# Row-max stage of the attention softmax: statistics-column setup and the mask wait

A Trainium2 kernel in raw Bass, reviewed for correctness before it was run.

## The reference

~~~python
import math
import jax, jax.numpy as jnp
from jax import lax
import numpy as np
D_MODEL = 1024
BATCH = 1
SEQ = 512
DEPTH = 1
N_META = 16
BLOCK_Q = 128
RMS_EPS = 1e-6
MLA_HEADS = 16
MLA_Q_RANK = 256
MLA_KV_RANK = 128
MLA_NOPE_DIM = 64
MLA_ROPE_DIM = 32
MLA_V_DIM = 64
MLA_WIDTH = MLA_HEADS * MLA_V_DIM
MLA_SCALE = 1.0 / math.sqrt(MLA_NOPE_DIM + MLA_ROPE_DIM)
ROPE_THETA = 10000.0
FOX_HEADS = 16
FOX_HEAD_DIM = 64
FOX_WIDTH = FOX_HEADS * FOX_HEAD_DIM
FOX_SCALE = 1.0 / math.sqrt(FOX_HEAD_DIM)
IN_SPLITS = (MLA_Q_RANK, MLA_KV_RANK, MLA_ROPE_DIM, MLA_WIDTH,
             FOX_WIDTH, FOX_WIDTH, FOX_WIDTH, FOX_HEADS, FOX_WIDTH,
             D_MODEL, D_MODEL)
IN_WIDTH = sum(IN_SPLITS)
def rmsnorm(x, g):
    xf = x.astype(jnp.float32)
    y = xf * lax.rsqrt(jnp.mean(xf * xf, axis=-1, keepdims=True) + RMS_EPS)
    return (y * g.astype(jnp.float32)).astype(x.dtype)
def rope(x, pos):
    half = x.shape[-1] // 2
    inv_freq = ROPE_THETA ** (-jnp.arange(half, dtype=jnp.float32) / half)
    ang = pos.astype(jnp.float32)[:, None] * inv_freq[None, :]
    cos, sin = jnp.cos(ang), jnp.sin(ang)
    x1 = x[..., :half].astype(jnp.float32)
    x2 = x[..., half:].astype(jnp.float32)
    return jnp.concatenate([x1 * cos - x2 * sin, x1 * sin + x2 * cos], axis=-1).astype(x.dtype)
def causal_block_attention(q, k, v, scale, cum=None):
    B, H, L, _ = q.shape
    n_real = L - N_META
    nb = n_real // BLOCK_Q
    key_pos = jnp.arange(L)
    def attend(qb, qpos, cq=None):
        s = jnp.einsum('bhqd,bhkd->bhqk', qb, k, preferred_element_type=jnp.float32) * scale
        if cq is not None:
            s = s + (cq[..., :, None] - cum[:, :, None, :])
        s = jnp.where(key_pos[None, :] <= qpos[:, None], s, -jnp.inf)
        p = jax.nn.softmax(s, axis=-1)
        return jnp.einsum('bhqk,bhkd->bhqd', p.astype(v.dtype), v)
    out_meta = attend(q[:, :, :N_META], key_pos[:N_META],
                      None if cum is None else cum[:, :, :N_META])
    def to_blocks(a):
        a = a[:, :, N_META:]
        a = a.reshape((B, H, nb, BLOCK_Q) + a.shape[3:])
        return jnp.moveaxis(a, 2, 0)
    xs = (to_blocks(q), key_pos[N_META:].reshape(nb, BLOCK_Q))
    if cum is not None:
        xs = xs + (to_blocks(cum),)
    out_real = lax.map(lambda args: attend(*args), xs)
    out_real = jnp.moveaxis(out_real, 0, 2).reshape(B, H, n_real, v.shape[-1])
    return jnp.concatenate([out_meta, out_real], axis=2)
def first_inputs(seed: int = 0) -> dict:
    key = jax.random.key(seed)
    ks = jax.random.split(key, 13)
    f32 = jnp.float32
    def gain(k, n):
        return 1.0 + 0.1 * jax.random.normal(k, (DEPTH, n), f32)
    def dense(k, fan_in, fan_out):
        return jax.random.normal(k, (DEPTH, fan_in, fan_out), f32) * fan_in ** -0.5
    return {
        'x': jax.random.normal(ks[0], (BATCH, SEQ, D_MODEL), f32),
        'meta_tokens': jax.random.normal(ks[1], (N_META, D_MODEL), f32),
        'pre_norm_g': gain(ks[2], D_MODEL),
        'w_in': dense(ks[3], D_MODEL, IN_WIDTH),
        'fox_forget_b': jax.random.uniform(ks[4], (DEPTH, FOX_HEADS), f32, 1.0, 4.0),
        'mla_q_norm_g': gain(ks[5], MLA_Q_RANK),
        'mla_kv_norm_g': gain(ks[6], MLA_KV_RANK),
        'w_uq': dense(ks[7], MLA_Q_RANK, MLA_HEADS * (MLA_NOPE_DIM + MLA_ROPE_DIM)),
        'w_ukv': dense(ks[8], MLA_KV_RANK, MLA_HEADS * (MLA_NOPE_DIM + MLA_V_DIM)),
        'w_br_mla': dense(ks[9], MLA_WIDTH, D_MODEL),
        'w_br_fox': dense(ks[10], FOX_WIDTH, D_MODEL),
        'w_out': dense(ks[11], D_MODEL, D_MODEL),
        'post_norm_g': gain(ks[12], D_MODEL),
    }
def first_block(x, meta_tokens, pre_norm_g, w_in, fox_forget_b, mla_q_norm_g, mla_kv_norm_g,
              w_uq, w_ukv, w_br_mla, w_br_fox, w_out, post_norm_g):
    B, S, D = x.shape
    L = S + N_META
    pos = jnp.arange(L)
    h = jnp.concatenate([jnp.broadcast_to(meta_tokens[None].astype(x.dtype), (B, N_META, D)), x], axis=1)
    split_idx = np.cumsum(IN_SPLITS)[:-1].tolist()
    def fox_heads(t):
        return t.reshape(B, L, FOX_HEADS, FOX_HEAD_DIM).transpose(0, 2, 1, 3)
    for l in range(DEPTH):
        u = rmsnorm(h, pre_norm_g[l])
        proj = u @ w_in[l]
        (cq, ckv, k_pe_raw, z_mla, fq, fk, fv, f_logit, z_fox, gate_a, gate_b) = jnp.split(proj, split_idx, axis=-1)
        q = (rmsnorm(cq, mla_q_norm_g[l]) @ w_uq[l]).reshape(B, L, MLA_HEADS, MLA_NOPE_DIM + MLA_ROPE_DIM).transpose(0, 2, 1, 3)
        kv = (rmsnorm(ckv, mla_kv_norm_g[l]) @ w_ukv[l]).reshape(B, L, MLA_HEADS, MLA_NOPE_DIM + MLA_V_DIM).transpose(0, 2, 1, 3)
        q_nope, q_pe = q[..., :MLA_NOPE_DIM], q[..., MLA_NOPE_DIM:]
        k_nope, v_mla = kv[..., :MLA_NOPE_DIM], kv[..., MLA_NOPE_DIM:]
        k_pe = rope(k_pe_raw, pos)[:, None]
        q_m = jnp.concatenate([q_nope, rope(q_pe, pos)], axis=-1)
        k_m = jnp.concatenate([k_nope, jnp.broadcast_to(k_pe, (B, MLA_HEADS, L, MLA_ROPE_DIM))], axis=-1)
        o_mla = causal_block_attention(q_m, k_m, v_mla, MLA_SCALE)
        o_mla = o_mla.transpose(0, 2, 1, 3).reshape(B, L, MLA_WIDTH)
        y_mla = (o_mla * jax.nn.silu(z_mla)) @ w_br_mla[l]
        log_f = jax.nn.log_sigmoid((f_logit + fox_forget_b[l]).astype(jnp.float32)).transpose(0, 2, 1)
        cum = jnp.cumsum(log_f, axis=-1)
        o_fox = causal_block_attention(fox_heads(fq), fox_heads(fk), fox_heads(fv), FOX_SCALE, cum)
        o_fox = o_fox.transpose(0, 2, 1, 3).reshape(B, L, FOX_WIDTH)
        y_fox = (o_fox * jax.nn.silu(z_fox)) @ w_br_fox[l]
        mixed = (jax.nn.sigmoid(gate_a) * y_mla + jax.nn.sigmoid(gate_b) * y_fox) @ w_out[l]
        h = h + rmsnorm(mixed, post_norm_g[l])
    return h[:, N_META:]
DEPTH_2 = 2
EPS = 1e-6
CONV_WIDTH = 3
A_HEADS = 8
A_HEAD_DIM = 64
A_WIDTH = A_HEADS * A_HEAD_DIM
POOL_WINDOWS = (2, 4, 8, 16)
B_GROUPS = len(POOL_WINDOWS)
B_GROUP_DIM = 128
B_WIDTH = B_GROUPS * B_GROUP_DIM
EVEN_IN = 3 * A_WIDTH + B_WIDTH
EVEN_MIX = A_WIDTH + B_WIDTH
CHUNK = 128
C_HEADS = 8
C_HEAD_DIM = 128
C_WIDTH = C_HEADS * C_HEAD_DIM
D_FF = 2816
N_EVEN = (DEPTH_2 + 1) // 2
N_ODD = DEPTH_2 // 2
def rms_norm(x, g):
    x32 = x.astype(jnp.float32)
    y = x32 * lax.rsqrt(jnp.mean(x32 * x32, axis=-1, keepdims=True) + EPS)
    return y.astype(x.dtype) * g
def causal_dwconv3(x, w):
    s = x.shape[1]
    xp = jnp.pad(x, ((0, 0), (CONV_WIDTH - 1, 0), (0, 0)))
    y = xp[:, 0:s] * w[0]
    for k in range(1, CONV_WIDTH):
        y = y + xp[:, k:k + s] * w[k]
    return y
def short_gated_conv(gate_b, gate_c, val, conv_w):
    return gate_b * causal_dwconv3(gate_c * val, conv_w)
def multiscale_pool(z, w_pool, pool_scale):
    b, s, _ = z.shape
    z32 = z.astype(jnp.float32).reshape(b, s, B_GROUPS, B_GROUP_DIM)
    cs = jnp.cumsum(z32, axis=1)
    pos = jnp.arange(1, s + 1, dtype=jnp.float32)[None, :, None]
    outs = []
    for g, w in enumerate(POOL_WINDOWS):
        csg = cs[:, :, g]
        shifted = jnp.pad(csg, ((0, 0), (w, 0), (0, 0)))[:, :s]
        count = jnp.minimum(pos, jnp.float32(w))
        outs.append((csg - shifted) / count - z32[:, :, g])
    pooled = jnp.stack(outs, axis=2).astype(z.dtype)
    mixed = jnp.einsum('bsgc,gcd->bsgd', pooled, w_pool)
    return mixed.reshape(b, s, B_WIDTH) * pool_scale
def chunked_spatial_gating(u, v, sgu_norm, w_spatial, b_spatial):
    b, s, _ = u.shape
    n = s // CHUNK
    vn = rms_norm(v, sgu_norm).reshape(b, n, CHUNK, C_HEADS, C_HEAD_DIM)
    mask = jnp.tril(jnp.ones((CHUNK, CHUNK), dtype=w_spatial.dtype))
    ws = w_spatial * mask
    gate = jnp.einsum('hts,bnshc->bnthc', ws, vn) + b_spatial.T[None, None, :, :, None]
    return u * gate.reshape(b, s, C_WIDTH)
def gated_conv_ffn(x, w_gate, w_up, conv_w, conv_b, w_down):
    g = jnp.einsum('bsd,df->bsf', x, w_gate)
    g = causal_dwconv3(g, conv_w) + conv_b
    up = jnp.einsum('bsd,df->bsf', x, w_up)
    return jnp.einsum('bsf,fd->bsd', jax.nn.silu(g) * up, w_down)
def second_inputs(seed: int = 0) -> dict:
    key = jax.random.key(seed)
    ks = jax.random.split(key, 20)
    f32 = jnp.float32
    nrm = lambda k, shape, s: jax.random.normal(k, shape, f32) * s
    return {
        "x": nrm(ks[0], (BATCH, SEQ, D_MODEL), 1.0),
        "norm_mix": 1.0 + nrm(ks[1], (DEPTH_2, D_MODEL), 0.05),
        "norm_ffn": 1.0 + nrm(ks[2], (DEPTH_2, D_MODEL), 0.05),
        "final_norm": 1.0 + nrm(ks[3], (D_MODEL,), 0.05),
        "w_in_even": nrm(ks[4], (N_EVEN, D_MODEL, EVEN_IN), D_MODEL ** -0.5),
        "conv_a": nrm(ks[5], (N_EVEN, CONV_WIDTH, A_WIDTH), CONV_WIDTH ** -0.5),
        "w_pool": nrm(ks[6], (N_EVEN, B_GROUPS, B_GROUP_DIM, B_GROUP_DIM), B_GROUP_DIM ** -0.5),
        "pool_scale": 1.0 + nrm(ks[7], (N_EVEN, B_WIDTH), 0.1),
        "w_out_even": nrm(ks[8], (N_EVEN, EVEN_MIX, D_MODEL), EVEN_MIX ** -0.5),
        "w_in_odd": nrm(ks[9], (N_ODD, D_MODEL, 2 * C_WIDTH), D_MODEL ** -0.5),
        "sgu_norm": 1.0 + nrm(ks[10], (N_ODD, C_WIDTH), 0.05),
        "w_spatial": nrm(ks[11], (N_ODD, C_HEADS, CHUNK, CHUNK), CHUNK ** -0.5),
        "b_spatial": 1.0 + nrm(ks[12], (N_ODD, C_HEADS, CHUNK), 0.05),
        "w_out_odd": nrm(ks[13], (N_ODD, C_WIDTH, D_MODEL), C_WIDTH ** -0.5),
        "w_ffn_gate": nrm(ks[14], (DEPTH_2, D_MODEL, D_FF), D_MODEL ** -0.5),
        "w_ffn_up": nrm(ks[15], (DEPTH_2, D_MODEL, D_FF), D_MODEL ** -0.5),
        "conv_ffn": nrm(ks[16], (DEPTH_2, CONV_WIDTH, D_FF), CONV_WIDTH ** -0.5),
        "b_conv_ffn": nrm(ks[17], (DEPTH_2, D_FF), 0.02),
        "w_ffn_down": nrm(ks[18], (DEPTH_2, D_FF, D_MODEL), D_FF ** -0.5),
    }
def second_block(x, norm_mix, norm_ffn, final_norm, w_in_even, conv_a, w_pool, pool_scale,
              w_out_even, w_in_odd, sgu_norm, w_spatial, b_spatial, w_out_odd,
              w_ffn_gate, w_ffn_up, conv_ffn, b_conv_ffn, w_ffn_down):
    h = x
    for layer in range(DEPTH_2):
        xn = rms_norm(h, norm_mix[layer])
        if layer % 2 == 0:
            i = layer // 2
            proj = jnp.einsum('bsd,de->bse', xn, w_in_even[i])
            a_b = proj[..., 0:A_WIDTH]
            a_c = proj[..., A_WIDTH:2 * A_WIDTH]
            a_v = proj[..., 2 * A_WIDTH:3 * A_WIDTH]
            z_b = proj[..., 3 * A_WIDTH:]
            y_a = short_gated_conv(a_b, a_c, a_v, conv_a[i])
            y_b = multiscale_pool(z_b, w_pool[i], pool_scale[i])
            mix = jnp.concatenate([y_a, y_b], axis=-1)
            h = h + jnp.einsum('bse,ed->bsd', mix, w_out_even[i])
        else:
            i = layer // 2
            proj = jax.nn.gelu(jnp.einsum('bsd,de->bse', xn, w_in_odd[i]), approximate=False)
            u = proj[..., :C_WIDTH]
            v = proj[..., C_WIDTH:]
            mix = chunked_spatial_gating(u, v, sgu_norm[i], w_spatial[i], b_spatial[i])
            h = h + jnp.einsum('bse,ed->bsd', mix, w_out_odd[i])
        hn = rms_norm(h, norm_ffn[layer])
        h = h + gated_conv_ffn(hn, w_ffn_gate[layer], w_ffn_up[layer], conv_ffn[layer],
                               b_conv_ffn[layer], w_ffn_down[layer])
    return rms_norm(h, final_norm)
def setup_inputs(seed=0):
    out = dict(first_inputs(seed))
    for name, value in second_inputs(seed + 1).items():
        if name != "x":
            out[name + "_2"] = value
    return out
def reference(
    x, meta_tokens, pre_norm_g, w_in, fox_forget_b, mla_q_norm_g, mla_kv_norm_g, w_uq, w_ukv,
    w_br_mla, w_br_fox, w_out, post_norm_g, norm_mix_2, norm_ffn_2, final_norm_2, w_in_even_2,
    conv_a_2, w_pool_2, pool_scale_2, w_out_even_2, w_in_odd_2, sgu_norm_2, w_spatial_2,
    b_spatial_2, w_out_odd_2, w_ffn_gate_2, w_ffn_up_2, conv_ffn_2, b_conv_ffn_2, w_ffn_down_2,
):
    x = first_block(
        x, meta_tokens, pre_norm_g, w_in, fox_forget_b, mla_q_norm_g, mla_kv_norm_g, w_uq,
        w_ukv, w_br_mla, w_br_fox, w_out, post_norm_g,
    )
    return second_block(
        x, norm_mix_2, norm_ffn_2, final_norm_2, w_in_even_2, conv_a_2, w_pool_2, pool_scale_2,
        w_out_even_2, w_in_odd_2, sgu_norm_2, w_spatial_2, b_spatial_2, w_out_odd_2,
        w_ffn_gate_2, w_ffn_up_2, conv_ffn_2, b_conv_ffn_2, w_ffn_down_2,
    )
_drawn_inputs = setup_inputs
def setup_inputs(seed=0):
    import zlib
    import numpy as np
    out = dict(_drawn_inputs(seed))
    spreads = {}
    factors = {'sgu_norm_2': 4.754, 'b_spatial_2': 3.314, 'b_conv_ffn_2': 6.063}
    for name, (base, spread) in spreads.items():
        noise = np.random.default_rng([zlib.crc32(name.encode()), seed]).standard_normal(out[name].shape)
        drawn = base * np.exp(spread * noise) if base else spread * noise
        out[name] = __import__('jax').numpy.asarray(drawn.astype(out[name].dtype))
    for name, factor in factors.items():
        out[name] = (out[name] * factor).astype(out[name].dtype)
    return out
~~~

## The kernel before

This version passed the check below.

Parts that the change does not touch are left out, as marked.

~~~python
from contextlib import ExitStack
import math
import numpy as np
import concourse.bass as bass
from concourse import mybir
F32 = mybir.dt.float32
F32R = mybir.dt.float32r
ACT = mybir.ActivationFunctionType
ALU = mybir.AluOpType
AX = mybir.AxisListType
P = 128
D = 1024
KT = D // P
SEQ = 512
META = 16
LEN = SEQ + META
HALF = LEN // 2
NQ = SEQ // P
EPS = 1e-6
HEADS = 16
PAIRS = HEADS // 2
STEPS = 2 * PAIRS
NOPE, ROPE = 64, 32
HD = 64
Q_RANK, KV_RANK = 256, 128
MLA_SCALE = 1.0 / math.sqrt(NOPE + ROPE)
FOX_SCALE = 1.0 / math.sqrt(HD)
ROPE_THETA = 10000.0
MASKED = -1e30
W_CQ = 0
W_CKV = W_CQ + Q_RANK
W_KPE = W_CKV + KV_RANK
W_ZM = W_KPE + ROPE
W_FQ = W_ZM + D
W_FK = W_FQ + D
W_FV = W_FK + D
W_F = W_FV + D
W_ZF = W_F + HEADS
W_GA = W_ZF + D
W_GB = W_GA + D
GROUPS = 4
DFF = 2816
FT = DFF // P
DOWN = (8, 8, 6)
C_HEADS = 8
UNIT = KT * P
VEC_ROWS = (("pre_g", 8), ("q_g", 2), ("kv_g", 1), ("post_g", 8), ("mix_g", 16), ("ffn_g", 16),
            ("pool_scale", 4), ("sgu_g", 8), ("conv_a", 12))
FFN_ROWS = 4 * FT
B_S, B_T, B_O, B_META = 4, 6, 7, 3
V_META = 256
ARENA = 2 * 2 * 2 * SEQ + 2 * 2 * 2 * LEN + 4 * NQ * P + 2 * P + 4 * NQ * SEQ + 2 * SEQ + 4 * SEQ + 2 * LEN
# ... lines 53 to 59 left out
N_VEC = sum(r for _, r in VEC_ROWS)
# ... lines 61 to 83 left out
KINDS, FIRST = plan_units()
def hybrid_blocks_kernel(nc, a, rope_t, consts, out):
    forget_dram = nc.dram_tensor("forget_rows", [HEADS, 2, LEN], F32, kind="Internal").ap()
    with ExitStack() as ctx:
        def sb(name, shape, dt=F32):
            return ctx.enter_context(nc.sbuf_tensor(name, shape, dt))
        sems = {}
        def sem(name):
            if name not in sems:
                sems[name] = ctx.enter_context(nc.semaphore(name))
            return sems[name]
        ps = ctx.enter_context(nc.psum_tensor("ps", [P, 8 * 512], F32))
# ... lines 96 to 160 left out
        ssx, rsx = st[:, 0:5], st[:, 5:10]
        mx, neg, rs, ri = (st[:, 10 + 8 * j:18 + 8 * j] for j in range(4))
        rtok, sstok = st[:, 42:46], st[:, 46:50]
        ssv, rsv = st[:, 50:54], st[:, 54:58]
        ssv_part = st[:, 10:18]
        sd = st[:, 58:63]
        HI, LO = 0, 1
        PASSES = ((HI, HI), (HI, LO), (LO, HI))
# ... lines 169 to 258 left out
        PRO = FIRST["pro"]
# ... lines 260 to 299 left out
        N_VEC_DMA = 16 * (len(VEC_ROWS) + 4)
# ... lines 301 to 308 left out
        def act_prologue(act):
# ... lines 310 to 322 left out
            act.wait_ge(sem("mask_z"), 1)
            act.copy(mask_w[:, SEQ - P:SEQ], cst[:, 128:256]).then_inc(sem("cst_r"), 1)
            act.wait_ge(sem("meta_t"), 2)
            act.copy(u[:, :, HI, 0:META], mt).then_inc(sem("u_hi"), 1)
# ... lines 327 to 515 left out
        MIX = FIRST["mix"]
# ... lines 517 to 642 left out
                    ins = product(pe, bank(1), c, u_real, (k,), start=k == 0, stop=k == KT - 1)
                else:
                    banks = ((0, 3), (2, 1))[j - 1]
                    for n, (ws, ms) in enumerate(PASSES):
                        for half, b in enumerate(banks):
                            ins = pe.matmul(bank(b, 0, HALF), w_tile(c + j, ws, k),
                                            u[:, k, ms, half * HALF:(half + 1) * HALF],
                                            start=k == 0 and n == 0, stop=k == KT - 1 and n == 2,
                                            skip_group_check=True)
                if k == KT - 1:
                    ins.then_inc(sem("w_used"), 1)
            def part(b):
                for m in range(3 * b, 3 * b + 3):
                    feature(*divmod(m, KT))
            return [lambda b=b: part(b) for b in range(8)]
        def products_gates(pe):
            def part(b):
                j, q = divmod(b, 4)
                if q == 0:
                    w_ready(pe, MIX + j)
                if b == 0:
                    pe.wait_ge(sem("k_split"), STEPS)
                ins = product(pe, bank(j), MIX + j, u_real, (2 * q, 2 * q + 1), start=q == 0, stop=q == 3)
                if q == 3:
                    ins.then_inc(sem("w_used"), 1)
            return [lambda b=b: part(b) for b in range(8)]
        def fox_v_transposes(pe, s):
            pe.wait_ge(sem("v_copied"), s - PAIRS + 1)
            for t in range(NQ):
                pe.transpose(bank(2, t * P, (t + 1) * P), v_f[:, 0, META + t * P:META + (t + 1) * P], ident)
            pe.transpose(bank(B_META, V_META, V_META + P, rows=slice(0, META)), v_f[:, 0, 0:META], ident) \
                .then_inc(sem("v_transposed"), 1)
        def pe_step(pe, s, attn, gemm, par, c, kk=0, i=0):
            parts = [None] * 8
            if gemm == "gates":
                parts = products_gates(pe)
            elif gemm:
                parts = (products_mla if gemm == "mla" else products_fox)(pe, s, c, kk, i)
            pr = s - 1
            for b in range(8):
                if attn:
                    pe_scores(pe, pr, b, attn == "fox", 1 - par, i)
                if parts[b]:
                    parts[b]()
                if attn and b:
                    pe_transposes(pe, pr, b - 1)
            if attn:
                pe_values(pe, pr, 0, (0, 1))
                pe_transposes(pe, pr, 7)
                pe_transposes_meta(pe, pr)
                pe_values(pe, pr, 0, (2, 3))
            if gemm == "fox":
                fox_v_transposes(pe, s)
            if attn:
                pe_values(pe, pr, 1)
        def act_exp(act, pr, b, fox):
            act.wait_ge(sem("neg"), 8 * pr + b + 1)
            if not (isinstance(pr, int) and pr == 0 and b < 2):
                act.wait_ge(sem("transposed"), 8 * pr + b - 1)
            act.activation(prob[:, b % 2, 512 - n_real(b):LEN], ps[:, s_cols(b)], ACT.Exp, bias=neg[:, b:b + 1],
                           scale=FOX_SCALE if fox else MLA_SCALE, accum_out=rs[:, b:b + 1]) \
                .then_inc(sem("exped"), 1)
        def p_views(b):
            hh, i = divmod(b, NQ)
            src = bank(B_T, 0, (i + 1) * P).rearrange("p (j n) -> p j n", n=P)
            hi, lo = (p_t[:, hh, part * NQ:part * NQ + i + 1, i * P:(i + 1) * P] for part in range(2))
            return src, hi, lo
        def act_p(act, pr, b):
            act.wait_ge(sem("transposed"), 8 * pr + b + 1)
            if not (isinstance(pr, int) and pr == 0):
                act.wait_ge(sem("values"), pr)
            if isinstance(pr, int) and pr == 0 and b == NQ:
                act.wait_ge(sem("forget_out"), 16)
            src, hi, _ = p_views(b)
            act.copy(hi, src).then_inc(sem("p_hi"), 1)
        def act_z(act, tile, b, c, kk=0, i=0):
            act.wait_ge(sem("w_used"), num(c, i, kk) + 1)
            z = bank(b) if isinstance(tile, int) else bank(b).rearrange("p (a n) -> p a n", a=1)
            act.copy(big[:, idx(tile), :], z).then_inc(sem("z_read"), 1)
        def act_silu(act, tile, n):
            tiles = big[:, tile:tile + n, :] if isinstance(tile, int) else big[:, bass.ds(tile, n), :]
            act.activation(tiles, tiles, ACT.Silu).then_inc(sem("z_silu"), 1)
        def q_pieces(gemm, par, heads=(0, 1)):
            slot, out_ = 2 * par, []
            for hh in heads:
                if gemm == "mla":
                    out_ += [(bank(hh, rows=slice(0, NOPE)), q_t[0:NOPE, slot + hh], slice(0, SEQ)),
                             (rot[64:96, hh, :], q_t[64:96, slot + hh], slice(0, SEQ))]
                else:
                    out_.append((bank(1, rows=slice(64 * hh, 64 * hh + 64)), q_t[0:HD, slot + hh], slice(0, SEQ)))
            return out_
        def k_pieces(gemm, par):
            slot = 2 * par
            if gemm == "mla":
                parts = ((bank(2), slice(META, LEN)), (bank(B_META, 0, META), slice(0, META)))
            else:
                parts = ((bank(0, 0, HALF), slice(0, HALF)), (bank(3, 0, HALF), slice(HALF, LEN)))
            return [(src[64 * hh:64 * hh + 64], k_t[0:HD, slot + hh], cols) for src, cols in parts for hh in range(2)]
        def v_pieces(part, gemm):
            src = bank(1 if gemm == "mla" else 2).rearrange("p (n h d) -> p n h d", n=NQ, h=2)
            dst = v_t[:, part].rearrange("p n h (a d) -> p n (h a) d", a=2)[:, :, 0:4:3, :]
            out_ = [(src, dst)]
            for hh in range(2):
                out_.append((bank(B_META, V_META + 64 * hh, V_META + 64 * hh + 64, rows=slice(0, META)),
                             v_m[32 * hh:32 * hh + META, part, 64 * hh:64 * hh + 64]))
            return out_
        def old_scores_done(eng, s):
            if not (isinstance(s, int) and s < 2):
                eng.wait_ge(sem("scores"), 8 * s - 8)
        def act_q_mla(act, s, hh, par):
            act.wait_ge(sem("rotated"), 2 * s + 2 - hh)
            act.wait_ge(sem("q1_done" if hh else "q_done"), s + 1)
            old_scores_done(act, s)
            for src, dst, cols in q_pieces("mla", par, (hh,)):
                ins = act.copy(dst[:, HI, cols], src)
            ins.then_inc(sem("q1_hi" if hh else "q_hi"), 1)
        def act_q_fox(act, s, c, par, kk=0, i=0):
            act.wait_ge(sem("w_used"), num(c, i, kk) + 1)
            old_scores_done(act, s)
            for src, dst, cols in q_pieces("fox", par):
                ins = act.copy(dst[:, HI, cols], src)
            ins.then_inc(sem("q_hi"), 1)
        def act_k(act, s, c, gemm, par, kk=0, i=0):
            if gemm == "mla":
                act.wait_ge(sem("k_done"), s + 1)
            else:
                act.wait_ge(sem("w_used"), num(c + 1, i, kk) + 1)
            old_scores_done(act, s)
            for src, dst, cols in k_pieces(gemm, par):
                ins = act.copy(dst[:, HI, cols], src)
            ins.then_inc(sem("k_hi"), 1)
        def act_v_copy(act, s, c, kk=0, i=0):
            act.wait_ge(sem("w_used"), num(c + 2, i, kk) + 1)
            if isinstance(s, int) and s == PAIRS:
                act.wait_ge(sem("q_split"), PAIRS)
            else:
                act.wait_ge(sem("v_transposed"), s - PAIRS)
            act.copy(v_f[:, 0, 0:HALF], bank(2, 0, HALF))
            act.copy(v_f[:, 0, HALF:LEN], bank(1, 0, HALF)).then_inc(sem("v_copied"), 1)
        def act_v(act, s, c, gemm, kk=0, i=0):
            if isinstance(s, int) and s == 0:
                act.wait_ge(sem("pads"), 1)
            else:
                act.wait_ge(sem("values"), s)
            if gemm == "mla":
                act.wait_ge(sem("w_used"), num(c + 1, i, kk) + 1)
            else:
                act.wait_ge(sem("v_transposed"), s - PAIRS + 1)
            act.wait_ge(sem("k_split"), s + 1)
            for src, dst in v_pieces(HI, gemm):
                ins = act.copy(dst, src)
            ins.then_inc(sem("v_hi"), 1)
        def act_step(act, s, attn, gemm, par, c, kk=0, i=0, nxt=None):
            pr = s - 1
            for b in range(8):
                if attn:
                    act_exp(act, pr, b, attn == "fox")
                if gemm == "mla":
                    if b == 0:
                        w_hi(act, c + 1, i, kk, "qkv")
                    elif b == 2:
                        act_z(act, s, 0, c, kk, i)
                        w_hi(act, c + 2, i, kk, "full")
                elif gemm == "gates":
                    if b in (0, 5):
                        w_hi(act, MIX + (1 if b == 0 else 2))
                elif gemm == "fox":
                    if b in (0, 3):
                        w_hi(act, c + (1 if b == 0 else 2), i, kk, "full")
                    elif b == 6:
                        w_hi(act, nxt, i, kk, "full")
                if attn and b:
                    act_p(act, pr, b - 1)
                if gemm in ("mla", "fox") and b == (2 if gemm == "mla" else 5):
                    act_k(act, s, c, gemm, par, kk, i)
                if gemm == "mla" and b in (5, 6):
                    act_q_mla(act, s, 6 - b, par)
                elif gemm == "fox" and b == 3:
                    act_q_fox(act, s, c, par, kk, i)
            if gemm == "fox":
                act_v_copy(act, s, c, kk, i)
            if attn:
                act_p(act, pr, 7)
                act.wait_ge(sem("pm_transposed"), pr + 1)
                act.copy(p_m[0:48, HI, :], bank(B_S, rows=slice(0, 48))).then_inc(sem("pm_hi"), 1)
            if gemm == "gates":
                w_hi(act, MIX + 3)
            if gemm == "mla":
                if par:
                    act.wait_ge(sem("z_read"), 2 * s + 1)
                w_hi(act, nxt, i, kk, "full")
                act_z(act, s + PAIRS, 2, c + 2, kk, i)
                if par:
                    act_silu(act, s - 1, 2)
            if isinstance(s, int) and s == PAIRS:
                act.wait_ge(sem("z_read"), 2 * PAIRS)
                act_silu(act, PAIRS, PAIRS)
            if gemm in ("mla", "fox"):
                act_v(act, s, c, gemm, kk, i)
        def dve_max(dve, pr, b, fox):
            dve.wait_ge(sem("cst_r"), 1)
            dve.wait_ge(sem("scores"), 8 * pr + b + 1)
            s = ps[:, s_cols(b)]
            dve.tensor_tensor_reduce(out=s, in0=s, in1=mask_w[:, SEQ - n_real(b):LEN], scale=1.0, scalar=-3.0e38,
                                     op0=ALU.add, op1=ALU.max, accum_out=mx[:, b:b + 1]).then_inc(sem("maxed"), 1)
            dve.wait_ge(sem("maxed"), 8 * pr + b + 1)
            dve.tensor_scalar(neg[:, b:b + 1], mx[:, b:b + 1], -(FOX_SCALE if fox else MLA_SCALE), None, ALU.mult) \
                .then_inc(sem("neg"), 1)
        def dve_norm(dve, pr, b):
            hh, i = divmod(b, NQ)
            dve.wait_ge(sem("exped"), 8 * pr + b + 1)
            dve.reciprocal(ri[:, b:b + 1], rs[:, b:b + 1]).then_inc(sem("recip"), 1)
            dve.wait_ge(sem("recip"), 8 * pr + b + 1)
            if b == 0:
                dve.wait_ge(sem("pads"), 2)
                if not (isinstance(pr, int) and pr == 0):
                    dve.wait_ge(sem("pm_transposed"), pr)
            real = prob[:, b % 2, 512 - n_real(b):512]
            dve.tensor_scalar(prob_m[:, i, 32 * hh:32 * hh + META], prob[:, b % 2, 512:LEN], ri[:, b:b + 1], None,
                              ALU.mult)
            dve.tensor_scalar(real, real, ri[:, b:b + 1], None, ALU.mult).then_inc(sem("normed"), 1)
        def dve_p(dve, pr, b):
            dve.wait_ge(sem("p_hi"), 8 * pr + b + 1)
            src, hi, lo = p_views(b)
            dve.tensor_tensor(lo, src, hi, ALU.subtract).then_inc(sem("p_split"), 1)
        def dve_rotate(dve, s, hh):
            dve.wait_ge(sem("q1_done" if hh else "q_done"), s + 1)
            if isinstance(s, int) and s == 0:
                dve.wait_ge(sem("vec"), 1)
            else:
                dve.wait_ge(sem("q_split"), s)
            dve.tensor_tensor(rot[64:96, hh, :], bank(hh, rows=slice(64, 96)), rope_s[64:96, 0, META:LEN], ALU.mult)
            dve.tensor_tensor(rt[64:96, hh, :], bank(hh, rows=slice(96, 128)), rope_s[64:96, 1, META:LEN],
                              ALU.mult).then_inc(sem("rotating"), 1)
        def pool_rotate(pool, s):
            for n, hh in enumerate((1, 0)):
                if n == 0 and isinstance(s, int) and s == 0:
                    pool.wait_ge(sem("pads"), 2)
                else:
                    pool.wait_ge(sem("rotated"), 2 * s + n)
                pool.wait_ge(sem("rotating"), 2 * s + n + 1)
                pool.tensor_tensor(rot[64:96, hh, :], rot[64:96, hh, :], rt[64:96, hh, :], ALU.add) \
                    .then_inc(sem("rotated"), 1)
        def dve_q(dve, s, gemm, par, heads=(0, 1)):
            head_1 = heads == (1,)
            dve.wait_ge(sem("q1_hi" if head_1 else "q_hi"), s + 1)
            for src, dst, cols in q_pieces(gemm, par, heads):
                ins = dve.tensor_tensor(dst[:, LO, cols], src, dst[:, HI, cols], ALU.subtract)
            ins.then_inc(sem("q1_split" if head_1 else "q_split"), 1)
        def dve_k(dve, s, gemm, par):
            dve.wait_ge(sem("k_hi"), s + 1)
            for src, dst, cols in k_pieces(gemm, par):
                ins = dve.tensor_tensor(dst[:, LO, cols], src, dst[:, HI, cols], ALU.subtract)
            ins.then_inc(sem("k_split"), 1)
        def dve_v(dve, s, gemm):
            dve.wait_ge(sem("v_hi"), s + 1)
            for (src, dst), (_, hi) in zip(v_pieces(LO, gemm), v_pieces(HI, gemm)):
                ins = dve.tensor_tensor(dst, src, hi, ALU.subtract)
            ins.then_inc(sem("v_split"), 1)
        def dve_gate(dve, pr, silus=PAIRS // 2 + 1):
            dve.wait_ge(sem("values"), pr + 1)
            dve.wait_ge(sem("z_silu"), silus)
            z = big[:, idx(pr), :]
            o = bank(B_O) if isinstance(pr, int) else bank(B_O).rearrange("p (a n) -> p a n", a=1)
            dve.tensor_tensor(z, o, z, ALU.mult).then_inc(sem("gated"), 1)
        def dve_step(dve, s, attn, gemm, par, c, kk=0, i=0, nxt=None):
            pr = s - 1
            for b in range(8):
                if attn:
                    dve_max(dve, pr, b, attn == "fox")
                if attn and b == 0:
                    if not (isinstance(s, int) and s == 1):
                        if isinstance(s, int):
                            dve_gate(dve, s - 2, min((s - 2) // 2 + 1, PAIRS // 2 + 1))
                        else:
                            dve_gate(dve, s - 2, i if attn == "mla" else PAIRS // 2 + 1)
                    dve_v(dve, s - 1, attn)
                if gemm == "mla":
                    if b == 3:
                        dve_k(dve, s, gemm, par)
                    elif b in (4, 5):
                        dve_rotate(dve, s, 5 - b)
                    elif b >= 6:
                        dve_q(dve, s, gemm, par, (7 - b,))
                elif gemm == "fox":
                    if b == 4:
                        dve_q(dve, s, gemm, par)
                    elif b == 6:
                        dve_k(dve, s, gemm, par)
                if attn:
                    dve_norm(dve, pr, b)
                if gemm == "mla":
                    if b == 0:
                        w_lo(dve, c + 1, i, kk, "qkv")
                    elif b == 2:
                        w_lo(dve, c + 2, i, kk, "full")
                elif gemm == "gates":
                    if b in (0, 5):
                        w_lo(dve, MIX + (1 if b == 0 else 2))
                elif gemm == "fox":
                    if b in (0, 3):
                        w_lo(dve, c + (1 if b == 0 else 2), i, kk, "full")
                    elif b == 6:
                        w_lo(dve, nxt, i, kk, "full")
                if attn and b:
                    dve_p(dve, pr, b - 1)
            if attn:
                dve_p(dve, pr, 7)
                dve.wait_ge(sem("pm_hi"), pr + 1)
                dve.tensor_tensor(p_m[0:48, LO, :], bank(B_S, rows=slice(0, 48)), p_m[0:48, HI, :], ALU.subtract) \
                    .then_inc(sem("pm_split"), 1)
            if gemm == "mla":
                w_lo(dve, nxt, i, kk, "full")
            elif gemm == "gates":
                w_lo(dve, MIX + 3)
                dve_gate(dve, pr)
        def pool_rows(pool, g, par):
            pool.wait_ge(sem("scores"), 8 * (g + PAIRS - 1))
            slots = slice(2 * par, 2 * par + 2)
            if isinstance(g, int):
                pool.wait_ge(sem("rotated"), 2 * PAIRS)
                for n, (dst, value) in enumerate(((q_t[64:96, slots], 0.0), (k_t[64:96, slots], 0.0),
                                                  (k_t[96:97, slots, HI, :], 1.0), (k_t[96:97, slots, LO, :], 0.0),
                                                  (q_t[64:65, slots, HI, :], -1.0))):
                    pool.memset(dst.bitcast(F32), value).then_inc(sem("aug"), 1)
                    pool.wait_ge(sem("aug"), 5 * g + n + 1)
                pool.wait_ge(sem("forget_out"), 16)
            h0 = 2 * g
            cum = forget_dram[bass.ds(h0, 2)]
            pool.dma_start(q_t[96:97, slots].bitcast(F32), cum[:, :, META:LEN].rearrange("(a h) j n -> a h j n", a=1)) \
                .then_inc(sem(f"rows{par}"), 16)
            pool.dma_start(k_t[64:65, slots].bitcast(F32),
                           cum.rearrange("(a h) j n -> a h j n", a=1)) \
                .then_inc(sem(f"rows{par}"), 16)
        def pool_attention(pool):
            pool_rotate(pool, 0)
            pool.wait_ge(sem("forget_lo"), 1)
            pool.dma_start(forget_dram, forget_r.bitcast(F32)).then_inc(sem("forget_out"), 16)
            with pool.Fori(1, PAIRS) as s:
                pool_rotate(pool, s)
            pool_rows(pool, 0, 0)
            pool_rows(pool, 1, 1)
            with pool.Fori(1, PAIRS // 2) as g:
                pool_rows(pool, 2 * g, 0)
                pool_rows(pool, 2 * g + 1, 1)
        def steps(eng, step):
            c0, c8 = FIRST[("attn", 0)], FIRST[("attn", PAIRS)]
            step(0, None, "mla", 0, c0, 0, 0, c0 + 3)
            step(1, "mla", "mla", 1, c0 + 3, 0, 0, c0 + 6)
            with eng.Fori(1, PAIRS // 2) as i:
                for par in range(2):
                    c = c0 + 3 * par
                    step(2 * i + par, "mla", "mla", par, c, 6, i, c + 3)
            step(PAIRS, "mla", "fox", 0, c8, 0, 0, c8 + 3)
            step(PAIRS + 1, "fox", "fox", 1, c8 + 3, 0, 0, c8 + 6)
            with eng.Fori(1, PAIRS // 2) as i:
                for par in range(2):
                    c = c8 + 3 * par
                    step(2 * i + (PAIRS + par), "fox", "fox", par, c, 6, i, c + 3)
            step(STEPS, "fox", "gates", 0, None, 0, PAIRS // 2)
        def load_attention(sp):
            def mla(s, c, kk, i):
                at_ = (s * P, s * 192, s * 256)
                if not isinstance(s, int):
                    at_ = tuple(sp.snap(x) for x in at_)
                w_load(sp, c, panel(w_in, W_ZM + at_[0]), i, kk)
                uq, ukv = a["w_uq"][0], a["w_ukv"][0]
                w_load(sp, c + 1, [
                    (lambda r: r[:, 0:384].rearrange("p (k n) -> p k n", k=2),
                     uq[:, bass.ds(at_[1], 192)].rearrange("(k p) n -> p k n", p=P)),
                    (lambda r: r[:, 384:640], ukv[:, bass.ds(at_[2], 256)])], i, kk)
                w_load(sp, c + 2, panel(w_in, W_ZF + at_[0]), i, kk)
            def fox(g, c, kk, i):
                at_ = g * P if isinstance(g, int) else sp.snap(g * P)
                for j, col in enumerate((W_FQ, W_FK, W_FV)):
                    w_load(sp, c + j, panel(w_in, col + at_), i, kk)
            c0, c8 = FIRST[("attn", 0)], FIRST[("attn", PAIRS)]
            for kind, c in ((mla, c0), (fox, c8)):
                kind(0, c, 0, 0)
                kind(1, c + 3, 0, 0)
                with sp.Fori(1, PAIRS // 2) as i:
                    kind(2 * i, c, 6, i)
                    kind(2 * i + 1, c + 3, 6, i)
        def load_mix(sp):
            def body(n, first, last):
                for j, (w, col) in enumerate(((w_in, W_GA), (w_in, W_GB), (a["w_br_mla"][0], 0),
                                              (a["w_br_fox"][0], 0))):
                    w_load(sp, MIX + j, panel(w, col + n * P), n, 4)
            loop(sp, KT, body)
        def pe_mix(pe):
            pe.wait_ge(sem("gated"), STEPS)
            def body(n, first, last):
                for j in range(2 if first else 0, 4):
                    c = MIX + j
                    w_ready(pe, c, n, 4)
                    if not first:
                        pe.wait_ge(sem("sig"), 2 * n - 1 + j) if j < 2 else pe.wait_ge(sem("branch"), 2 * n - 3 + j)
                    if j < 2:
                        moving = u_real
                    else:
                        moving = lambda k, part, j=j: o_r[:, 8 * (j - 2) + k, part, :]
                    ready = (lambda k: pe.wait_ge(sem("o_lo"), 8 * (j - 2) + k + 1)) if first else None
                    product(pe, bank(j), c, moving, ready=ready).then_inc(sem("w_used"), 1)
# ... lines 1046 to 1098 left out
        NORMS = ("out", "e", "eo", "down0", "oo", "down1")
# ... lines 1100 to 1218 left out
        OUT = FIRST["out"]
# ... lines 1220 to 1305 left out
        EZ, EC, POOL = FIRST["even_z"], FIRST["even_c"], FIRST["pool"]
        CH = 4 * P
# ... lines 1308 to 1544 left out
        OV, OU = FIRST["odd_v"], FIRST["odd_u"]
# ... lines 1546 to 1609 left out
        V_CHUNKS = {4: (0,), 5: (1,), 6: (2,), 7: (3,), 8: (4, 5), 9: (6, 7)}
# ... lines 1611 to 1838 left out
_INS = ["x", "meta_tokens", "pre_norm_g", "w_in", "fox_forget_b", "mla_q_norm_g", "mla_kv_norm_g", "w_uq",
# ... lines 1840 to 1843 left out
def kernel(**inputs):
# ... lines 1845 to 1848 left out
    def declare(name, array):
        arrays[f"in_{name}_dram"] = array
        return nc.dram_tensor(f"in_{name}_dram", array.shape, mybir.dt.from_np(array.dtype),
# ... lines 1852 to 1856 left out
    out = nc.dram_tensor("out_dram", (1, SEQ, D), F32, kind="ExternalOutput").ap()
# ... lines 1858 to 1861 left out
~~~

## The change

The vector engine's row-max routine now waits for the causal mask once per step, at the first block. The mask is built once and the engine runs its blocks in order, so the other seven waits are redundant. The routine also clears each block's max column before the masked add-and-max reduction writes its result there. Each block's accumulator column then starts from a known value in every step.

~~~diff
--- before.py
+++ after.py
@@ -839,10 +839,12 @@
                 act_silu(act, PAIRS, PAIRS)
             if gemm in ("mla", "fox"):
                 act_v(act, s, c, gemm, kk, i)
         def dve_max(dve, pr, b, fox):
-            dve.wait_ge(sem("cst_r"), 1)
+            if b == 0:
+                dve.wait_ge(sem("cst_r"), 1)
             dve.wait_ge(sem("scores"), 8 * pr + b + 1)
+            dve.memset(mx[:, b:b + 1], 0.0)
             s = ps[:, s_cols(b)]
             dve.tensor_tensor_reduce(out=s, in0=s, in1=mask_w[:, SEQ - n_real(b):LEN], scale=1.0, scalar=-3.0e38,
                                      op0=ALU.add, op1=ALU.max, accum_out=mx[:, b:b + 1]).then_inc(sem("maxed"), 1)
             dve.wait_ge(sem("maxed"), 8 * pr + b + 1)
~~~

## The check

The check is the build for the chip, then a run in the instruction-level simulator with its race detector on. The run must end, and the outputs must be finite and agree with the reference within bounds. The ways it can end:

A. it passes
B. a data race: two accesses to the same memory (SBUF, PSUM or DRAM) that nothing orders, a PSUM bank conflict among them
C. a semaphore race: a wait that different increments can meet, or an increment or clear that is not ordered with a wait and can change what the wait sees
D. deadlock or hang: instructions wait on each other for ever, whether the build finds the cycle, the simulator stops, or the run times out
E. NaN or inf turns up in an output or on the way
F. wrong values: finite, but they differ from the reference by more than the check allows
G. a read of memory that was never written or still holds another tile's data, or an access out of bounds
H. the build refuses the kernel: no space, an operand or instruction that the hardware rules do not allow, or a check of the builder such as low-precision accumulation
I. the chip stops the program with an error

## The review, before the run

The change touches three things: the `cst_r` wait, the column `mx[:, b:b+1]`, and the order of DVE instructions inside `dve_max`.

**Mask wait.** `cst_r` is raised by the ScalarE copy into `mask_w` in `act_prologue`, and `dve_max` waits for the value 1. Every attention step on DVE runs `for b in range(8)`, so b = 0 always comes first. Blocks 1 to 7 follow on the same queue. Once DVE has seen `cst_r >= 1`, the write to `mask_w` is ordered before all later reads. This holds in the unrolled steps and in both `Fori` loops. Safe.

**Counts.** The memset carries no `then_inc`, so `maxed` still rises once per block. The wait `8 * pr + b + 1` still matches: 8 per step, with pr from 0 to 15. `neg`, `exped` and `scores` are unchanged. No new wait exists, so there is no new cycle and no ambiguous increment.

**Old reader of the column.** The previous step's `tensor_scalar(neg..., mx...)` reads `mx[:, b]` and raises `neg`. ScalarE waits for that in `act_exp` and raises `exped`. DVE waits for `exped` at `8 * pr + b + 1` in `dve_norm`, before the next step begins. The memset of step pr + 1 is therefore ordered after the read of step pr. Safe.

**The two writers of the column.** The code now reads:

`dve.memset(mx[:, b:b+1], 0.0)`
`dve.tensor_tensor_reduce(... accum_out=mx[:, b:b + 1]).then_inc(sem("maxed"), 1)`

Both write the same four bytes in every partition. The memset raises no semaphore, and no DVE wait stands between the two. The `scores` wait comes before the memset, and the `maxed` wait comes after the reduction. Only program order on one engine separates the writes.

The rest of the kernel does not treat program order as enough on DVE or GpSimd. In this routine, DVE waits for its own `maxed` before reading `mx`. `dve_norm` waits for its own `recip` before using `ri`. `pool_rows` has a same-engine write-after-write: it clears `q_t[64:96, slots]`, then writes -1 into `q_t[64:65, slots, HI, :]`. It raises and waits for `aug` after each memset rather than once at the end.

The Trainium skill's page "VectorE: DVE Perf Modes" says the drain between DVE instructions is not a visibility fence. Its measurement is of read-after-write, so it does not settle write-after-write alone. It also describes an instruction with an accumulator output as two instructions, the second writing the accumulator. A detector that orders same-engine accesses only through semaphores would report this pair at the first block, pr = 0, b = 0. One that accepts in-order writes would let it through.

**Numerics.** The reduction has its own seed, `scalar=-3.0e38`, and the earlier version passed without any clear, so `accum_out` replaces the column. If it did combine with zero, the shift would be max(0, m), which cancels in the softmax. Either reading gives finite and correct values. Should the memset land last, the shift is 0, and moderate scores still normalise correctly. Wrong values are an unlikely first symptom.

**Shapes and rules.** The memset is fp32, [128, 1], in SBUF on DVE, which is an ordinary operand. `mx` is `st[:, 10:18]`, so b = 0 to 7 stays inside it. `ssv_part` shares these columns, but the reduction already wrote the same bytes at this point, so that exposure is unchanged. PSUM accesses, including the in-place `out=s, in0=s`, keep their order.

The place that deserves the least trust is the unsynchronised pair of writes to `mx[:, b:b+1]`. The care taken over `aug` suggests that such a pair has to be separated by a semaphore.

Chances: A 0.31, B 0.60, C 0.01, D 0.01, E 0.01, F 0.03, G 0.01, H 0.01, I 0.01.

Forecast: B.

## The result

The version failed with a data race.

~~~text
RaceCondition: Single-core race (core 0)
WRITE(stats) without proper synchronization with prior op WRITE(stats) which is DVE instruction #73, but this WRITE is only synchronized with DVE instructions through #71.
Prior Instruction I-3793 : DVE Memset wait:S[scores]>=1 out=[dt.float32@stats_set+10:[[64, 128], [1, 1]]] mode=Const constant=0 
Current Instruction I-3794 : DVE TENSOR_TENSOR_REDUCE_ADD_MAX out=[dt.float32@ps_set+2432:[[4096, 128], [1, 144]], dt.float32@stats_set+10:[[64, 128], [1, 1]]] in=[dt.float32@ps_set+2432:[[4096, 128], [1, 144]], dt.float32@mask_w_set+384:[[528, 128], [1, 144]], -300000000000000000000000000000000000000, 1] isa_opcode=174 verify=True op_name=TENSOR_TENSOR_REDUCE_ADD_MAX rd1_en=True subdim=0 shape=CustomDveShape.TTSS imm2=0.0 row=1 perf_max=0 stateful=False 
~~~

## The repair

A later version passed the same check. Against the failing version:

~~~diff
--- before.py
+++ after.py
@@ -837,19 +837,19 @@
             if isinstance(s, int) and s == PAIRS:
                 act.wait_ge(sem("z_read"), 2 * PAIRS)
                 act_silu(act, PAIRS, PAIRS)
             if gemm in ("mla", "fox"):
                 act_v(act, s, c, gemm, kk, i)
         def dve_max(dve, pr, b, fox):
             if b == 0:
                 dve.wait_ge(sem("cst_r"), 1)
             dve.wait_ge(sem("scores"), 8 * pr + b + 1)
-            dve.memset(mx[:, b:b + 1], 0.0)
+            dve.memset(st[0:1, 58:59], 0.0)
             s = ps[:, s_cols(b)]
             dve.tensor_tensor_reduce(out=s, in0=s, in1=mask_w[:, SEQ - n_real(b):LEN], scale=1.0, scalar=-3.0e38,
                                      op0=ALU.add, op1=ALU.max, accum_out=mx[:, b:b + 1]).then_inc(sem("maxed"), 1)
             dve.wait_ge(sem("maxed"), 8 * pr + b + 1)
             dve.tensor_scalar(neg[:, b:b + 1], mx[:, b:b + 1], -(FOX_SCALE if fox else MLA_SCALE), None, ALU.mult) \
                 .then_inc(sem("neg"), 1)
         def dve_norm(dve, pr, b):
             hh, i = divmod(b, NQ)
             dve.wait_ge(sem("exped"), 8 * pr + b + 1)
~~~

## Why

**The fault.** Two lines of `dve_max` write the same column. The first is `dve.memset(mx[:, b:b + 1], 0.0)`. The second is the reduction, through `accum_out=mx[:, b:b + 1]`. The memset has no `then_inc`, and no wait stands between the two lines.

The `scores` wait comes before the memset; the message shows it on that instruction, as `wait:S[scores]>=1`. The `maxed` wait comes after the reduction and is met by the reduction itself. Neither can separate the pair. Only program order on the vector engine does.

**How the message comes about.** `mx` is the j = 0 slice of `st[:, 10 + 8 * j:18 + 8 * j]`, so `mx[:, 0:1]` is column 10 of `stats`. Both instructions name `stats_set+10:[[64, 128], [1, 1]]`: 128 partitions, one element.

`S[scores]>=1` is `8 * pr + b + 1` with pr = 0 and b = 0. The 144 columns and the offset `mask_w_set+384` agree: `SEQ - n_real(b)` is 384 when `n_real(b)` is 128, and the 16 meta columns make 144. That is the first block of `step(1, "mla", "mla", 1, ...)`, the first step with attention.

The memset is DVE instruction #73. The reduction is synchronised only with DVE instructions through #71. The checker therefore gave no credit for program order between these two writes on the vector engine. It stopped at this pair, in the first block. The same two lines run for every pr and b, so later blocks carry the same pair; no run reached them.

**The repair.** One line changes: the memset now writes `st[0:1, 58:59]`. That element belongs to `sd = st[:, 58:63]`, outside `mx`. Within the routine, the column the reduction writes then has one writer, and the following read is covered by the `maxed` wait. The conflicting access is gone, so this is a cure for the pair rather than a hidden copy of it.

No clearing is lost that the result needs. The version before the change had no memset and passed, and the repaired version passes without clearing `mx`.

The new target is rewritten at every block. Each of these memsets is followed by a reduction on the same engine and by a wait for that reduction's `maxed`. The repaired version passed with this pattern and with whatever else uses `sd`.

In the printed routine the relocated memset supplies nothing to the max. The smallest repair in meaning is to delete it (not run in combination with the guarded wait). One way to keep a clear of `mx` is a semaphore raised by the memset and waited for before the reduction (not run).

**What has nothing to do with it.** The guard `if b == 0:` around the `cst_r` wait stays in the repaired version, which passes.

**Not settled.** The message does not say what DVE instruction #72 is, nor which wait brought the knowledge up to #71. No run shows what values the failing version would have produced.

## On a chip

Harm on a chip is not shown. The Trainium skill's page "VectorE: DVE Perf Modes" reports stale same-engine reads after writes when no semaphore intervenes, but it measures no pair of writes. By the code, a memset landing last would leave a shift of 0, which cancels in the softmax unless exponentials overflow or all of a row's exponentials underflow.

## The review in hindsight

The review was right in letter and place. It listed the two writers of `mx[:, b:b+1]`, saw that "The `scores` wait comes before the memset, and the `maxed` wait comes after the reduction", and named the first block, pr = 0, b = 0, which is where the checker stopped.

What decided it was the comparison with the rest of the kernel. The five `aug` memsets in `pool_rows` include a same-engine pair of overlapping writes, with a raise and a wait after each memset.

One step claimed too much. "Either reading gives finite and correct values" was stated with no bound on the scores. If the column combined with zero and a row's scaled maximum were very negative, every exponential in that row could underflow and the row sum would be zero. The safer ground was the version before the change, which had no clear and passed, and which the review also cited. This does not affect the forecast.

## What to carry to other kernels

When a change adds an initialising write, list every later writer of the same bytes, including an `accum_out`, and look for a wait or an explicit drain that covers the first write and stands before the second. In this check, program order on one engine did not order two writes. A wait placed before the first write or after the second does nothing for the pair. Ask also whether the clear is needed: here the column's own producer writes it, and the versions that do not clear the column passed.
